# A change to a kernel

A Trainium2 kernel in raw Bass. Each change is traced through the code before it is run; then its result is given, and at the end why.

## The inputs

From the reference program:

~~~python
D_MODEL = 1024
BATCH = 1
SEQ = 1024
DEPTH = 2
DEC_BATCH = 8
DEC_SEQ = 8
PAST_LEN = 512
PAGE_SIZE = 128
N_META = 16
BLOCK = 128
N_EVEN = (DEPTH + 1) // 2
N_ODD = DEPTH // 2
H_A = 8
DH_A = 64
W_A = H_A * DH_A
SB_BIAS_LO = 5.0
SB_BIAS_HI = 9.0
H_B = 8
DH_B = 64
W_B = H_B * DH_B
R_DECAY = 64
R_ICLR = 64
R_GATE = 128
B_COLS = 3 * W_B + R_DECAY + R_ICLR + R_GATE
AB_COLS = 3 * W_A + B_COLS
H_C = 4
DK_C = 128
DV_C = 256
QK_C = H_C * DK_C
V_C = H_C * DV_C
CONV_W = 4
C_COLS = 2 * QK_C + V_C + 2 * H_C + V_C
D_FF = math.ceil(8 * D_MODEL / 3 / 256) * 256
RMS_EPS = 1e-6
GN_EPS = 64e-5
kernel_name = 'sb_rwkv7_mlstm_hybrid_step'
~~~

The reference program's inputs, by name, type and shape:

~~~text
x_prompt: float32 [1, 1024, 1024]
x_sample: float32 [8, 8, 1024]
cache_k: float32 [1, 40, 128, 8, 64]
cache_v: float32 [1, 40, 128, 8, 64]
page_table: int32 [8, 4]
state_wkv: float32 [1, 8, 8, 64, 64]
state_shift: float32 [1, 8, 1792]
state_mlstm_c: float32 [1, 8, 4, 128, 256]
state_mlstm_n: float32 [1, 8, 4, 128]
state_mlstm_m: float32 [1, 8, 4]
state_conv: float32 [1, 8, 3, 1024]
meta_tokens: float32 [16, 1024]
g_mix_pre: float32 [2, 1024]
g_mix_post: float32 [2, 1024]
g_ffn_pre: float32 [2, 1024]
g_ffn_post: float32 [2, 1024]
w_in_ab: float32 [1, 1024, 3328]
w_out_ab: float32 [1, 1024, 1024]
sb_bias: float32 [1, 8]
rwkv_mu: float32 [1, 1792]
rwkv_w0: float32 [1, 512]
rwkv_w_decay_up: float32 [1, 64, 512]
rwkv_a0: float32 [1, 512]
rwkv_w_iclr_up: float32 [1, 64, 512]
rwkv_w_gate_up: float32 [1, 128, 512]
rwkv_k_k: float32 [1, 512]
rwkv_k_a: float32 [1, 512]
rwkv_r_k: float32 [1, 512]
rwkv_ln_w: float32 [1, 512]
rwkv_ln_b: float32 [1, 512]
w_in_c: float32 [1, 1024, 3080]
conv_w: float32 [1, 4, 1024]
conv_b: float32 [1, 1024]
mlstm_b_i: float32 [1, 4]
mlstm_b_f: float32 [1, 4]
mlstm_norm_w: float32 [1, 1024]
w_out_c: float32 [1, 1024, 1024]
w_ffn_gate: float32 [2, 1024, 2816]
w_ffn_up: float32 [2, 1024, 2816]
w_ffn_down: float32 [2, 2816, 1024]
~~~

## The kernel

This version passes the check below. Parts that the changes do not touch are left out, as marked.

~~~python
from contextlib import ExitStack
from itertools import accumulate
from math import exp
import concourse.bass as bass
from concourse import mybir
ALU = mybir.AluOpType
ACT = mybir.ActivationFunctionType
F32 = mybir.dt.float32
F32R = mybir.dt.float32r
I32 = mybir.dt.int32
ds = bass.ds
P = 128
D_MODEL = 1024
KT = D_MODEL // P
N_META, SEQ = 16, 1024
TP = N_META + SEQ
NSEQ, LSEQ = 8, 8
TS = NSEQ * LSEQ
T = TP + TS
NCH = 3
CW = T // NCH
NH, DH = 8, 64
NPAIR = NH // 2
B_TILES = 14
# ... lines 25 to 28 left out
RMS_EPS, GN_EPS = 1e-6, 64e-5
# ... lines 30 to 32 left out
TILES = [(0, N_META)] + [(N_META + P * j, P) for j in range(SEQ // P)] + [(TP, TS)]
def chunk(c):
    return slice(c * CW, (c + 1) * CW)
class Stage:
    def __init__(self, nc, name):
        self.nc, self.name, self.ctx, self.semaphores = nc, name, ExitStack(), []
# ... lines 39 to 50 left out
        for sem in self.semaphores:
            self.nc.release_semaphore(sem)
        return done
    def sb(self, name, shape, dt=F32):
        return self.ctx.enter_context(self.nc.sbuf_tensor(f"{self.name}_{name}", shape, dt))
    def sem(self, name):
        self.semaphores.append(self.nc.alloc_semaphore(name=f"{self.name}_{name}"))
        return self.semaphores[-1]
    def sems(self, name, n):
        return [self.sem(f"{name}{k}") for k in range(n)]
    def pool_dma_sem(self, name):
        return self.nc.alloc_semaphore(name=f"{self.name}_{name}")
    def block(self):
        return self.ctx.enter_context(self.nc.Block())
EXP_LN_SET = 6
def load_exp_ln(nc, act):
    act.add_instruction(mybir.InstLoadActFuncSet(act_func_set_id=EXP_LN_SET, name=nc.get_next_instruction_name(),
                                                 engine=mybir.EngineType.Activation))
class Steps:
    def __init__(self, *names):
        self.names = names
        self.at = {n: k for k, n in enumerate(names)}
        assert len(self.at) == len(names)
    def __call__(self, name, i=0):
        return i * len(self.names) + (self.at[name] + 2)
    def before(self, i):
# ... lines 77 to 83 stand in the diff
        ("earlier", 1.0, 0.0, ALU.is_gt, -1, 1),
# ... lines 85 to 93 stand in the diff
                pool.memset(c[name][:, :], value).then_inc(filled, 1)
            pool.memset(c["ones"][:, :], 1.0).then_inc(filled, 1)
            pool.memset(c["neg_ones"][:, :], -1.0).then_inc(filled, 1)
            pool.memset(c["pair_ones"][:, :], 0.0).then_inc(filled, 1)
            pool.wait_ge(filled, len(built) + 3)
# ... lines 99 to 106 left out
            pool.affine_select(out=same, in_=c["ones"][0:TS, 0:TS].rearrange("r (b t) -> r b t", t=LSEQ),
                               compare_op=ALU.is_ge, fill=0.0, base=0, pattern=[[-LSEQ, NSEQ], [0, LSEQ]],
                               channel_multiplier=1).then_inc(made, 1)
            pool.wait_ge(made, len(built) + 3)
            pool.affine_select(out=same, in_=same, compare_op=ALU.is_ge, fill=0.0, base=LSEQ - 1,
                               pattern=[[LSEQ, NSEQ], [0, LSEQ]], channel_multiplier=-1).then_inc(made, 1)
            pool.wait_ge(made, len(built) + 4)
            for m in ("earlier", "up_to", "later_row"):
# ... lines 115 to 237 stand in the diff
        self.eps, self.eps_set = s.sb("sum_eps", [P, 1]), s.sem("sum_eps_set")
        self.squared, self.added, self.summed = s.sem("y_squared"), s.sem("y_sq_added"), s.sem("y_summed")
        self.weighed, self.log_done, self.exp_done, self.rstd_done = (s.sem(n) for n in
                                                                      ("y_weighed", "y_log", "y_exp", "y_rstd"))
    def on_pool(self, pool):
        pool.memset(self.eps[:, :], RMS_EPS).then_inc(self.eps_set, 1)
    def on_tensor(self, pe):
        for ch in range(NCH):
            pe.wait_ge(self.added, (KT - 1) * NCH - (NCH - 1 - ch))
            pe.matmul(self.banks(ch), self.c["ones"][:, :], self.ysum[:, chunk(ch)], start=True, stop=True
                      ).then_inc(self.summed, 1)
    def on_act(self, act):
        act.wait_ge(self.eps_set, 1)
        for ch in range(NCH):
# ... lines 252 to 276 left out
class Added:
    def __init__(self, src, y, rstd, post, pre, hi, lo):
        self.src, self.y, self.rstd, self.post, self.pre, self.hi, self.lo = src, y, rstd, post, pre, hi, lo
    def enter(self, s, c, bank):
        self.c, self.bank = c, bank
        self.eps, self.eps_set = s.sb("x_eps", [P, 1]), s.sem("x_eps_set")
        self.scaled, self.added = s.sem("y_scaled"), s.sem("x_added")
        self.hi_done, self.lo_done, self.sq_done = s.sem("x_hi_done"), s.sem("x_lo_done"), s.sem("x_sq_done")
        self.summed, self.log_done, self.rstd_done = s.sem("x_summed"), s.sem("x_log"), s.sem("x_rstd")
        self.order = [(ch, k) for ch in range(NCH) for k in range(KT)]
    def on_pool(self, pool):
        pool.memset(self.eps[:, :], RMS_EPS).then_inc(self.eps_set, 1)
    def on_act(self, act, between):
# ... lines 290 to 292 left out
        def root(ch):
            at = self.rstd[:, chunk(ch)]
            act.wait_ge(self.summed, ch + 1)
            act.activation(at, self.bank, ACT.Ln, bias=self.eps[:, 0:1], scale=1.0 / D_MODEL).then_inc(self.log_done, 1)
            act.wait_ge(self.log_done, ch + 1)
            act.activation(at, at, ACT.Exp, scale=-0.5).then_inc(self.rstd_done, 1)
        LAG = 3
        act.wait_ge(self.eps_set, 1)
        for n, (ch, k) in enumerate(self.order):
# ... lines 302 to 344 left out
def three_passes(pe, out, w_hi, w_lo, x_hi, x_lo, first, last):
    pe.matmul(out, w_hi, x_hi, start=first, stop=False)
    pe.matmul(out, w_hi, x_lo, start=False, stop=False)
    return pe.matmul(out, w_lo, x_hi, start=False, stop=last)
def project_qkv(nc, name, c, x, w, store, edge, conv_w, conv_b, conv_state, conv_in):
# ... lines 350 to 352 left out
    W = PAD + TP + NSEQ * SEQ_W
# ... lines 354 to 356 left out
        w_raw = s.sb("w_raw", [P, 2, KT, P])
        w_hi, w_lo = s.sb("w_hi", [P, 2, KT, P], F32R), s.sb("w_lo", [P, 2, KT, P], F32R)
# ... lines 359 to 361 left out
        ps = s.ctx.enter_context(nc.psum_tensor(f"{name}_ps", [P, 2, 3, 512], F32))
        sum_ps = s.ctx.enter_context(nc.psum_tensor(f"{name}_sum_ps", [P, 512], F32))
        conv_ps = s.ctx.enter_context(nc.psum_tensor(f"{name}_conv_ps", [P, 512], F32))
        raw_in, hi_done, lo_done = s.sems("raw_in", 2), s.sems("hi_done", 2), s.sems("lo_done", 2)
        unit_done, copied = s.sems("unit_done", 2), s.sems("copied", 2)
# ... lines 367 to 371 left out
        hi, lo = x.hi, x.lo
        x.enter(s, c, sum_ps[:, 0:CW])
        w_tiles = w.rearrange("(k p) n -> p k n", p=P)
        samples_at = PAD + TP
        block = s.block()
# ... lines 377 to 380 left out
            def load(i, p):
                sp.dma_start(w_raw[:, p, :, :], w_tiles[:, :, ds(i * 256 + p * P, P)]).then_inc(raw_in[p], 16)
# ... lines 383 to 396 left out
            def split(i, p):
                act.wait_ge(raw_in[p], (i + 1) * 16)
                act.wait_ge(unit_done[p], i * 3 + 1)
                act.activation(w_hi[:, p, :, :], w_raw[:, p, :, :], ACT.Copy).then_inc(hi_done[p], 1)
# ... lines 401 to 438 left out
            def split(i, p):
                dve.wait_ge(hi_done[p], i + 1)
                dve.tensor_tensor(w_lo[:, p, :, :], w_raw[:, p, :, :], w_hi[:, p, :, :].bitcast(F32),
                                  ALU.subtract).then_inc(lo_done[p], 1)
# ... lines 443 to 539 left out
def project_heads(nc, name, c, hi, lo, w, mix, rstd, move=None):
    n = KT // 2
    with Stage(nc, name) as s:
        w_raw = s.sb("w_raw", [P, 2, KT, P])
        w_hi, w_lo = s.sb("w_hi", [P, 2, KT, P], F32R), s.sb("w_lo", [P, 2, KT, P], F32R)
        ysum, sq = s.sb("ysum", [P, T]), s.sb("sq", [P, 2, T])
        ps = s.ctx.enter_context(nc.psum_tensor(f"{name}_ps", [P, 2, 3, 512], F32))
        raw_in, hi_done, lo_done = s.sems("raw_in", 2), s.sems("hi_done", 2), s.sems("lo_done", 2)
        unit_done, copied = s.sems("unit_done", 2), s.sems("copied", 2)
        x_hi_done, x_lo_done, moved = s.sem("x_hi_done"), s.sem("x_lo_done"), s.sem("moved")
        sums = Sums(s, c, ysum, rstd, lambda ch: ps[:, 0, ch, 0:CW])
        w_tiles = w.rearrange("(k p) n -> p k n", p=P)
        units = [(u // 2, u % 2) for u in range(KT)]
        block = s.block()
# ... lines 554 to 564 left out
        def _(pool):
            sums.on_pool(pool)
        @block.scalar
        def _(act):
            def split(u):
                i, p = units[u]
                act.wait_ge(raw_in[p], (i + 1) * 16)
                if i:
                    act.wait_ge(unit_done[p], i * 3)
                act.activation(w_hi[:, p, :, :], w_raw[:, p, :, :], ACT.Copy).then_inc(hi_done[p], 1)
# ... lines 575 to 598 left out
            def split(u):
                i, p = units[u]
                dve.wait_ge(hi_done[p], i + 1)
                dve.tensor_tensor(w_lo[:, p, :, :], w_raw[:, p, :, :], w_hi[:, p, :, :].bitcast(F32),
                                  ALU.subtract).then_inc(lo_done[p], 1)
# ... lines 604 to 645 left out
def ffn(nc, name, c, x, w_gate, w_up, w_down, acc):
    with Stage(nc, name) as s:
        w_raw = s.sb("w_raw", [P, 2, KT, P])
        w_hi, w_lo = s.sb("w_hi", [P, 3, KT, P], F32R), s.sb("w_lo", [P, 3, KT, P], F32R)
        gate, h = s.sb("gate", [P, NCH, CW]), s.sb("h", [P, NCH, CW])
        h_hi, h_lo = s.sb("h_hi", [P, 2, T], F32R), s.sb("h_lo", [P, 2, T], F32R)
        ps = s.ctx.enter_context(nc.psum_tensor(f"{name}_ps", [P, 8, 512], F32))
        SLABS = 6
        raw_in, w_hi_done, w_lo_done = s.sems("raw_in", SLABS), s.sems("w_hi_done", SLABS), s.sems("w_lo_done", SLABS)
# ... lines 655 to 661 left out
        hi, lo = x.hi, x.lo
        x.enter(s, c, ps[:, 7, 0:CW])
        ysum = w_raw[:, :, :, :].rearrange("p x k n -> p (x k n)")[:, 0:T]
        sums = Sums(s, c, ysum, x.rstd, lambda ch: ps[:, ch, 0:CW], by=h)
        tiles = {0: w_gate.rearrange("(k p) n -> p k n", p=P), 1: w_up.rearrange("(k p) n -> p k n", p=P)}
        block = s.block()
# ... lines 668 to 676 left out
        def _(pool):
            x.on_pool(pool)
            sums.on_pool(pool)
        @block.scalar
        def _(act):
            def split(i, m):
                act.wait_ge(raw_in[m], (i + 1) * 16)
                done, per_pass, value = slot_free[m]
                act.wait_ge(done, i * per_pass + (value + 1))
                act.activation(w_hi[:, m % 3, :, :], w_raw[:, m % 2, :, :], ACT.Copy).then_inc(w_hi_done[m], 1)
# ... lines 687 to 730 left out
            def split(i, m):
                dve.wait_ge(w_hi_done[m], i + 1)
                dve.tensor_tensor(w_lo[:, m % 3, :, :], w_raw[:, m % 2, :, :], w_hi[:, m % 3, :, :].bitcast(F32),
                                  ALU.subtract).then_inc(w_lo_done[m], 1)
# ... lines 735 to 866 left out
def store_added(nc, c, xT, y, rstd, post, o):
    with Stage(nc, "store") as s:
        y_out = s.sb("y_out", [P, 2, D_MODEL])
        ps = s.ctx.enter_context(nc.psum_tensor("store_ps", [P, 8, 512], F32))
        scaled, added = s.sem("scaled"), s.sem("added")
        turned, copied, stored = s.sem("turned"), s.sem("copied"), s.sems("stored", 2)
        block = s.block()
        dst = [o["y_prompt"][0, P * j:P * j + P, :] for j in range(SEQ // P)] \
# ... lines 875 to 906 left out
        def _(act):
            for n, (_, rows) in enumerate(TILES[1:]):
                if n >= 2:
                    act.wait_ge(stored[n % 2], 16 * (n // 2))
                for half in range(2):
                    u = 2 * n + half
                    act.wait_ge(turned, u + 1)
                    act.activation(y_out[0:rows, n % 2, half * 512:half * 512 + 512], ps[0:rows, u % 8, :], ACT.Copy
                                   ).then_inc(copied, 1)
        @block.sync
        def _(sp):
            n_tiles = len(TILES) - 1
            for n, (_, rows) in enumerate(TILES[1:]):
                sp.wait_ge(copied, 2 * n + 2)
# ... lines 921 to 946 stand in the diff
        ps = s.ctx.enter_context(nc.psum_tensor(f"{name}_ps", [P, n, P], F32))
        turned, copied, stored = s.sem("turned"), s.sem("copied"), s.sem("stored")
        block = s.block()
        @block.tensor
        def _(pe):
            for k in range(n):
                pe.transpose(ps[0:rows, k, :], src[:, k, :], c["ident"][:, :]).then_inc(turned, 1)
        @block.vector
        def _(dve):
            dve.wait_ge(turned, n)
            dve.tensor_copy(out[:, :], ps[0:rows, :, :].rearrange("r k n -> r (k n)")).then_inc(copied, 1)
        @block.sync
        def _(sp):
            sp.wait_ge(copied, 1)
# ... lines 961 to 971 stand in the diff
    EXTRAS.append([(f"vT{ch}", f"bonus{ch}") for ch in range(NCH)])
    bank_of = {EXTRAS[j][ch][0]: (NCH * j + ch) % 2 for j in range(5) for ch in range(NCH)}
# ... lines 974 to 990 left out
    PE, ACTS, DVE = Steps(*extra_order), Steps(*act_n), Steps(*dve_n)
    evicted_by = {n: (DVE, f"norm_max{n[4]}") if n[:4] == "norm" else (DVE, n) if n[:5] == "bonus" else
# ... lines 993 to 999 stand in the diff
        k_tok, v_tok = s.sb("k_tok", [P, len(TILES), P]), s.sb("v_tok", [P, len(TILES), P])
        up_w, gate_w = s.sb("up_w", [P, P]), s.sb("gate_w", [P, P])
# ... lines 1002 to 1007 left out
        al_ro, be_ka, raw, norm = xT[:, 0:2, :], xT[:, 2:4, :], xT[:, 4:7, :], xT[:, 7, :]
        log_w, iclr, gate, cum = (mix[:, k, :] for k in range(4))
# ... lines 1010 to 1016 stand in the diff
        pe_done, act_done, dve_done = s.sem("pe_done"), s.sem("act_done"), s.sem("dve_done")
# ... lines 1018 to 1024 stand in the diff
        def vec(name):
# ... lines 1026 to 1042 stand in the diff
                    sp.dma_start(pars[:, k, :], vec(name)).then_inc(params_in, 16)
                for k in range(3):
                    sp.dma_start(pars[:, MU_R + k, :], vec("rwkv_mu")[:, 4 * k:4 * k + 4]).then_inc(params_in, 16)
# ... lines 1046 to 1049 left out
            for i in range(NPAIR):
                for j in range(1, 6):
                    load(nth(i, j), j % 2, slice((i + COLS[j]) * P, (i + COLS[j] + 1) * P))
                load(nth(i, 6), 0, slice((i + COLS[0] + 1) * P, (i + COLS[0] + 2) * P))
                if i + 1 < NPAIR:
                    sp.wait_ge(pe_done, PE("gate2", i))
# ... lines 1056 to 1062 stand in the diff
            pool.sem_inc(saved, 1)
            def store(dst, src, done=stored):
                pool.dma_start(dst, src).then_inc(done, 16)
# ... lines 1066 to 1091 left out
        def _(pe):
            def unit_chunk(u, slot, ch):
                for k in range(KT):
                    mm = three_passes(pe, ps[:, slot, ch, in_bank], w_hi[:, slot, k, :], w_lo[:, slot, k, :],
                                      hi[:, k, chunk(ch)], lo[:, k, chunk(ch)], k == 0, k == KT - 1)
                mm.then_inc(unit_done[slot], 1)
            def small_product(i, name, w, moving):
                ch, bank = int(name[-1]), bank_of[name]
                pe.matmul(extra[:, bank, in_bank], w, moving[:, chunk(ch)], start=True, stop=True).then_inc(pe_done, 1)
            def turn(name, src):
                q, bank = int(name[-1]), bank_of[name]
# ... lines 1103 to 1114 left out
            def extra_product(i, name):
# ... lines 1116 to 1136 left out
                elif what == "kT":
                    if ch == 0:
                        pe.wait_ge(copied[1], (nth(i, 3) + 1) * 3)
                    turn(name, out_sb[:, 1, :])
                else:
# ... lines 1142 to 1160 stand in the diff
                    pe.wait_ge(lo_done[slot], u + 1)
                    pe.wait_ge(copied[slot], u * 3)
# ... lines 1163 to 1167 left out
        def _(act):
            def step(ins):
                ins.then_inc(act_done, 1)
            def split(u, slot):
                act.wait_ge(raw_in[slot], (u + 1) * 16)
                act.wait_ge(unit_done[slot], u * 3)
                act.activation(w_hi[:, slot, :, :], w_raw[:, slot, :, :], ACT.Copy).then_inc(hi_done[slot], 1)
# ... lines 1175 to 1181 left out
            def first_split(slot):
                act.wait_ge(raw_in[slot], 16)
                act.activation(w_hi[:, slot, :, :], w_raw[:, slot, :, :], ACT.Copy).then_inc(hi_done[slot], 1)
# ... lines 1185 to 1187 left out
            def tokens(i, name, dst):
                q, bank = int(name[-1]), bank_of[name]
                act.wait_ge(pe_done, PE(name, i))
                if q < 2:
                    step(act.activation(dst[:, 4 * q:4 * q + 4, :], extra[:, bank, :].rearrange("r (k n) -> r k n", n=P),
                                        ACT.Copy))
                else:
# ... lines 1195 to 1204 stand in the diff
                if slot == 0:
                    split(1, 0)
                copy_edge(0, slot, slice(at, at + 1))
# ... lines 1208 to 1259 left out
        def _(dve):
            def step(ins):
                ins.then_inc(dve_done, 1)
            def split(u, slot):
                dve.wait_ge(hi_done[slot], u + 1)
                dve.tensor_tensor(w_lo[:, slot, :, :], w_raw[:, slot, :, :], w_hi[:, slot, :, :].bitcast(F32),
                                  ALU.subtract).then_inc(lo_done[slot], 1)
# ... lines 1267 to 1274 left out
                                         ).then_inc(done, 1)
            def mixed(i, k, u, slot, before):
                dve.wait_ge(copied[slot], (u + 1) * 3)
# ... lines 1278 to 1287 stand in the diff
            shifted(low_rank[:, :], out_sb[:, 0, :], mu2[:, 0:1], slice(12, 13), once_dve, 0)
            dve.wait_ge(copied[1], 3)
            dve.wait_ge(once_dve, 4)
            shifted(gate_in[:, :], out_sb[:, 1, :], mu2[:, 1:2], slice(13, 14), once_dve, 4)
            dve.tensor_scalar(pars[:, KEEP, :], pars[:, K_A, :], -1.0, 1.0, ALU.mult, ALU.add).then_inc(once_dve, 1)
# ... lines 1293 to 1361 left out
class FirstPair:
    def __init__(self, nc, ctx, prep):
        self.prep = prep
        self.al_ro, self.be_ka, self.v_feat = (
            ctx.enter_context(nc.sbuf_tensor(f"ahead_{name}", shape, F32))
            for name, shape in (("al_ro", [P, 2, 2, T]), ("be_ka", [P, 2, 2, T]), ("v_feat", [P, 2, T])))
        self.loaded = [nc.alloc_semaphore(name=f"ahead_loaded{slot}") for slot in range(2)]
    def of_pair(self, i, k, n):
        return self.prep[(i * 6 + k) * P:(i * 6 + k + n) * P, :].rearrange("(x p) t -> p x t", p=P)
    def load(self, sp, i):
        sp.dma_start(self.be_ka[:, i % 2, :, :], self.of_pair(i, 2, 2)).then_inc(self.loaded[i % 2], 16)
        sp.dma_start(self.al_ro[:, i % 2, :, :], self.of_pair(i, 0, 2)).then_inc(self.loaded[i % 2], 16)
        sp.dma_start(self.v_feat[:, i % 2:i % 2 + 1, :], self.of_pair(i, 4, 1)).then_inc(self.loaded[i % 2], 16)
def attention_sample(nc, c, proj, v_new, cache_k, cache_v, page_table, bias, mix, block_drams, ahead,
                     edge, shift_prompt, shift_sample):
    W = NSEQ * NH * LSEQ
    with Stage(nc, "atts") as s:
        q, k_new = s.sb("q", [P, NPAIR, TS]), s.sb("k_new", [P, NPAIR, TS])
        q_diag = s.sb("q_diag", [P, NPAIR, NSEQ, 2, LSEQ])
        WIN = 2 * NH * LSEQ
# ... lines 1382 to 1392 left out
        sum_ps = s.ctx.enter_context(nc.psum_tensor("atts_sum_ps", [P, W], F32))
# ... lines 1394 to 1400 left out
        turned, kT_done = s.sem("turned"), s.sem("kT_done")
        EDGES = (8, B_TILES - 8)
        shift_out = s.sb("shift_out", [NSEQ + 1, EDGES[0] * P])
        shift_ps = s.ctx.enter_context(nc.psum_tensor("atts_shift_ps", [P, EDGES[0], P], F32))
        edges_turned, edges_copied, edges_stored = s.sem("edges_turned"), s.sem("edges_copied"), s.pool_dma_sem("edges_stored")
        edges_saved = s.sem("edges_saved")
        z_mm, z_scaled, z_capped, exp_done, log_done, sp_max = (
            s.sem(n) for n in ("z_mm", "z_scaled", "z_capped", "exp_done", "log_done", "sp_max"))
# ... lines 1409 to 1411 left out
        block = s.block()
# ... lines 1413 to 1629 left out
BLOCK = 16
# ... lines 1631 to 1634 left out
        half = size // 2
# ... lines 1636 to 1658 left out
        rows = BLOCK - 1 - k
        of = scratch[:, 0:rows * k].rearrange("z (i j) -> z i j", j=k)
# ... lines 1661 to 1668 left out
BLOCKS = 4 * P // BLOCK
# ... lines 1670 to 1672 left out
def attention_and_rwkv(nc, c, a, o, qk_in, v_tokens, bias, early, carry, mix, strict_d, t_d, u_d):
    PARTS = [[9, 0], [1, 2], [3, 4], [5, 6], [7, 8]]
    NT, NG = len(TILES), len(PARTS)
    SAMPLE, LAST = 9, 8
# ... lines 1677 to 1691 left out
        tiles = groups[g]
# ... lines 1693 to 1708 left out
        tiles = []
        for N in groups[g - 1]:
# ... lines 1711 to 1714 left out
    at = r_steps.index(("strict", 1)) + 1
# ... lines 1716 to 1728 left out
        at = r_steps.index(("s", NT * i + LAST)) + 1
# ... lines 1730 to 1743 left out
    first = [n == 0 or steps[n - 1][7] for n in range(NS)]
# ... lines 1745 to 1818 left out
    PE, ACTS, DVE = Steps(*pe_n), Steps(*act_n), Steps(*dve_n)
# ... lines 1820 to 1836 left out
        blocks, turned = s.sb("blocks", [BLOCKS, BLOCK * BLOCK]), s.sb("turned", [BLOCKS, BLOCK * BLOCK])
# ... lines 1838 to 1848 left out
        ps = s.ctx.enter_context(nc.psum_tensor("rwkv_ps", [P, 5, 512], F32))
# ... lines 1850 to 1855 left out
        sp_, later, w = s.sb("sp", [P, 2, G]), s.sb("later", [P, 3, G]), s.sb("w", [P, 2, G])
        att = s.ctx.enter_context(nc.psum_tensor("attp_ps", [P, 3, G], F32))
        Z, LOG, O = 0, 1, 2
        in_bank = slice(0, CW)
        bias_in, q_loaded, k_loaded, v_loaded = s.sem("bias_in"), s.sems("q_loaded", 2), s.sems("k_loaded", 2), s.sems("v_loaded", 2)
        z_mm, z_scaled, z_capped, exp_done, log_done = (s.sem(n) for n in
                                                        ("z_mm", "z_scaled", "z_capped", "exp_done", "log_done"))
        sp_done, summed, later_mm = (s.sem(n) for n in ("sp_done", "summed", "later_mm"))
# ... lines 1864 to 1871 left out
        block = s.block()
# ... lines 1873 to 1979 left out
            pool.tensor_scalar(not_earlier[:, :], c["earlier"][:, :], BIG, -BIG, ALU.mult, ALU.add).then_inc(once_zero, 1)
# ... lines 1981 to 2480 left out
                step(dve.scalar_tensor_tensor(out=state[:, :], in0=moved_in, scalar=scale, in1=c["pair_ones"][:, :],
                                              op0=ALU.mult, op1=ALU.mult))
# ... lines 2483 to 2599 left out
    DVE = Steps(*dve_n)
    hi, lo = x.hi, x.lo
    with Stage(nc, "og") as s:
        w_raw = s.sb("w_raw", [P, 2, KT, P])
        w_hi, w_lo = s.sb("w_hi", [P, 2, KT, P], F32R), s.sb("w_lo", [P, 2, KT, P], F32R)
        out_sb = s.sb("out_sb", [P, 2, T])
        g_all, g_in = s.sb("g_all", [P, KT, 64]), s.sb("g_in", [P, KT, 2 * HC])
# ... lines 2607 to 2612 left out
        bias = s.sb("bias", [HC, 2])
# ... lines 2614 to 2631 left out
            def load(u):
                i, p = units[u]
                if i:
                    sp.wait_ge(w_lo_done[p], i)
                sp.dma_start(w_raw[:, p, :, :], tiles[:, :, u * P:u * P + P]).then_inc(raw_in[p], 16)
# ... lines 2637 to 2723 left out
            def split(u):
                i, p = units[u]
                act.wait_ge(raw_in[p], (i + 1) * 16)
                if i:
                    act.wait_ge(unit_done[p], i * 3)
                act.activation(w_hi[:, p, :, :], w_raw[:, p, :, :], ACT.Copy).then_inc(w_hi_done[p], 1)
# ... lines 2730 to 2770 left out
            def split(u):
                i, p = units[u]
                dve.wait_ge(w_hi_done[p], i + 1)
                dve.tensor_tensor(w_lo[:, p, :, :], w_raw[:, p, :, :], w_hi[:, p, :, :].bitcast(F32), ALU.subtract
                                  ).then_inc(w_lo_done[p], 1)
# ... lines 2776 to 3362 left out
def program(nc, a, o):
    dram = lambda name, shape: nc.dram_tensor(name, shape, F32).ap()
    qk_ab, prep = dram("qk_ab", [2 * NPAIR * P, T]), dram("rwkv_prep", [NPAIR * 6 * P, T])
# ... lines 3366 to 3368 left out
    with ExitStack() as whole:
        def sb(ctx, name, shape, dt=F32):
            return ctx.enter_context(nc.sbuf_tensor(name, shape, dt))
        c = {n: sb(whole, n, [P, P]) for n in CONSTANTS} | {n: sb(whole, n, [TS, TS]) for n in SAMPLE_CONSTANTS}
        mix = sb(whole, "mix", [P, KT, T])
        gains = sb(whole, "gains", [P, 2 * len(GAINS), KT])
# ... lines 3375 to 3383 stand in the diff
            with ExitStack() as ctx:
                hi, lo = parts(ctx, f"heads{layer}")
                project_heads(nc, f"out{layer}", c, hi, lo, w_out, mix, rstd, move=move)
            with ExitStack() as ctx:
                hi, lo = parts(ctx, f"ffn_in{layer}")
# ... lines 3389 to 3405 stand in the diff
                             a["cache_v"][0], a["page_table"], a["sb_bias"], mix, block_drams, ahead,
                             edge, o["shift_prompt"][0], o["shift_sample"][0])
            attention_and_rwkv(nc, c, a, o, qk_ab, v_tokens, a["sb_bias"], ahead, carry, mix, *block_drams)
        xT = sb(whole, "xT", [P, KT, T])
        rstd = sb(whole, "rstd", [P, T])
        output_and_ffn(0, a["w_out_ab"][0], xT, rstd, move=(xT[:, :, :], x_dram))
        with ExitStack() as layer:
            edge = sb(layer, "conv_edge", [P, QK_TILES, NSEQ + 1, CONV_W - 1])
# ... lines 3414 to 3418 left out
            with ExitStack() as ctx:
                hi, lo = parts(ctx, "pre1")
# ... lines 3421 to 3459 left out
~~~

## The check

Each version is built for the chip and then run in the instruction-level simulator with its race detector on. The run must end, and the outputs must be finite and agree with the reference within bounds. A version can fail by a data race, a semaphore race, a deadlock, NaN or inf, wrong values, a read of memory that it has not written, or a refusal by the build. The simulator fills memory that was never written with NaN and refuses most reads of bytes that still belong to an earlier tile.

## Change 1, to the kernel above

~~~diff
--- before.py
+++ after.py
@@ -77,7 +77,10 @@
         return i * len(self.names) + 1
 def part_waits(engine, parted):
     engine.sem_inc(parted, 1)
-def constants(nc, c):
+CONSTANTS = ("ident", "neg_tri", "earlier", "up_to", "later_row", "ones", "neg_ones", "pair_ones")
+SAMPLE_CONSTANTS = ("same_seq", "same_seq_earlier", "same_seq_up_to", "same_seq_later_row")
+GAINS = ("g_mix_pre", "g_mix_post", "g_ffn_pre", "g_ffn_post")
+def load_tokens(nc, c, a, xT, gains, rstd, shift_in, first_weights):
     built = [
         ("ident", 0.0, 1.0, ALU.not_equal, 1, -1),
         ("neg_tri", -1.0, 0.0, ALU.is_ge, 1, -1),
@@ -85,9 +88,35 @@
         ("up_to", 1.0, 0.0, ALU.is_ge, -1, 1),
         ("later_row", 1.0, 0.0, ALU.is_gt, 1, -1),
     ]
-    with Stage(nc, "const") as s:
-        filled, made = s.sem("filled"), s.sem("made")
+    N = len(TILES)
+    LAST_OF = [max(n for n, (at, _) in enumerate(TILES) if at < (ch + 1) * CW) for ch in range(NCH)]
+    with Stage(nc, "load") as s:
+        x_in, shift_src = s.sb("x_in", [P, N, D_MODEL]), s.sb("shift_src", [NSEQ, B_TILES * P])
+        sq, ysum, eps = s.sb("sq", [P, 2, KT, P]), s.sb("ysum", [P, T]), s.sb("eps", [P, 1])
+        ps = s.ctx.enter_context(nc.psum_tensor("load_ps", [P, 3, KT, P], F32))
+        sum_ps = s.ctx.enter_context(nc.psum_tensor("load_sum_ps", [P, 512], F32))
+        shift_ps = s.ctx.enter_context(nc.psum_tensor("load_shift_ps", [P, 512], F32))
+        shift_turns = shift_ps[:, 0:B_TILES * NSEQ].rearrange("p (k b) -> p k b", b=NSEQ)
+        filled, made, eps_set = s.sem("filled"), s.sem("made"), s.sem("eps_set")
+        loaded, shift_loaded, gains_in = s.sems("loaded", N), s.sem("shift_loaded"), s.sem("gains_in")
+        turned, low_copied, high_copied, squared = (s.sem(k) for k in ("turned", "low_copied", "high_copied", "squared"))
+        halved, added, summed, log_done, rstd_done = (s.sem(k) for k in ("halved", "added", "summed", "log_done", "rstd_done"))
+        shift_turned, shift_copied = s.sem("shift_turned"), s.sem("shift_copied")
         block = s.block()
+        src = ([a["meta_tokens"]] + [a["x_prompt"][0, P * j:P * j + P, :] for j in range(SEQ // P)]
+               + [a["x_sample"].rearrange("s t d -> (s t) d")])
+        @block.sync
+        def _(sp):
+            for n, (_, rows) in enumerate(TILES):
+                sp.dma_start(x_in[0:rows, n, :], src[n]).then_inc(loaded[n], 16)
+            sp.dma_start(shift_src[:, :], a["state_shift"][0]).then_inc(shift_loaded, 16)
+            first_weights(sp)
+            with nc.allow_non_contiguous_dma("columns of gains"):
+                for k, name in enumerate(GAINS):
+                    for layer in range(2):
+                        sp.dma_start(gains[:, 2 * k + layer, :], a[name][layer].rearrange("(k p) -> p k", p=P)
+                                     ).then_inc(gains_in, 16)
+            sp.wait_ge(gains_in, 16 * 2 * len(GAINS))
         @block.gpsimd
         def _(pool):
             for n, (name, value, _, _, _, _) in enumerate(built):
@@ -115,123 +144,96 @@
                 pool.tensor_tensor(c["same_seq_" + m][:, :], c["same_seq"][:, :], c[m][0:TS, 0:TS], ALU.mult
                                    ).then_inc(made, 1)
             pool.wait_ge(made, len(built) + 7)
-CONSTANTS = ("ident", "neg_tri", "earlier", "up_to", "later_row", "ones", "neg_ones", "pair_ones")
-SAMPLE_CONSTANTS = ("same_seq", "same_seq_earlier", "same_seq_up_to", "same_seq_later_row")
-GAINS = ("g_mix_pre", "g_mix_post", "g_ffn_pre", "g_ffn_post")
-def load_tokens(nc, c, a, xT, gains):
-    with Stage(nc, "load") as s:
-        x_in = s.sb("x_in", [P, 2, D_MODEL])
-        loaded, turned, copied, gains_in = s.sems("loaded", 2), s.sem("turned"), s.sem("copied"), s.sem("gains_in")
-        ps = s.ctx.enter_context(nc.psum_tensor("load_ps", [P, 8, 512], F32))
-        block = s.block()
-        src = ([a["meta_tokens"]] + [a["x_prompt"][0, P * j:P * j + P, :] for j in range(SEQ // P)]
-               + [a["x_sample"].rearrange("s t d -> (s t) d")])
-        @block.sync
-        def _(sp):
-            for n, (_, rows) in enumerate(TILES):
-                if n >= 2:
-                    sp.wait_ge(turned, 2 * (n - 1))
-                sp.dma_start(x_in[0:rows, n % 2, :], src[n]).then_inc(loaded[n % 2], 16)
-            with nc.allow_non_contiguous_dma("columns of gains"):
-                for k, name in enumerate(GAINS):
-                    for layer in range(2):
-                        sp.dma_start(gains[:, 2 * k + layer, :], a[name][layer].rearrange("(k p) -> p k", p=P)
-                                     ).then_inc(gains_in, 16)
-            sp.wait_ge(gains_in, 16 * 2 * len(GAINS))
+            pool.memset(eps[:, :], RMS_EPS).then_inc(eps_set, 1)
         @block.tensor
         def _(pe):
+            def total(ch):
+                pe.wait_ge(added, LAST_OF[ch] + 1)
+                if ch:
+                    pe.wait_ge(log_done, ch)
+                pe.matmul(sum_ps[:, 0:CW], c["ones"][:, :], ysum[:, chunk(ch)], start=True, stop=True).then_inc(summed, 1)
+            pe.wait_ge(made, 1)
             for n, (_, rows) in enumerate(TILES):
-                pe.wait_ge(loaded[n % 2], 16 * (n // 2 + 1))
-                for half in range(2):
-                    bank = (2 * n + half) % 8
-                    if 2 * n + half >= 8:
-                        pe.wait_ge(copied, 2 * n + half - 7)
-                    for k in range(4):
-                        t = pe.transpose(ps[:, bank, k * P:k * P + rows],
-                                         x_in[0:rows, n % 2, (4 * half + k) * P:(4 * half + k + 1) * P],
-                                         c["ident"][0:rows, 0:rows])
-                    t.then_inc(turned, 1)
+                pe.wait_ge(loaded[n], 16)
+                if n >= 3:
+                    pe.wait_ge(low_copied, n - 2)
+                    pe.wait_ge(high_copied, n - 2)
+                for k in range(KT):
+                    mm = pe.transpose(ps[:, n % 3, k, 0:rows], x_in[0:rows, n, k * P:k * P + P], c["ident"][0:rows, 0:rows])
+                mm.then_inc(turned, 1)
+                if n == LAST_OF[0] + 3:
+                    pe.wait_ge(filled, len(built) + 3)
+                    total(0)
+            total(1)
+            pe.wait_ge(shift_loaded, 16)
+            for k in range(B_TILES):
+                mm = pe.transpose(shift_turns[:, k, :], shift_src[:, k * P:k * P + P], c["ident"][0:NSEQ, 0:NSEQ])
+            mm.then_inc(shift_turned, 1)
+            total(2)
+        @block.scalar
+        def _(act):
+            def root(ch):
+                at = rstd[:, chunk(ch)]
+                act.wait_ge(summed, ch + 1)
+                act.activation(at, sum_ps[:, 0:CW], ACT.Ln, bias=eps[:, 0:1], scale=1.0 / D_MODEL).then_inc(log_done, 1)
+                act.wait_ge(log_done, ch + 1)
+                act.activation(at, at, ACT.Exp, scale=-0.5).then_inc(rstd_done, 1)
+            load_exp_ln(nc, act)
+            act.wait_ge(eps_set, 1)
+            for n, (at, rows) in enumerate(TILES):
+                act.wait_ge(turned, n + 1)
+                act.activation(xT[:, KT // 2:KT, at:at + rows], ps[:, n % 3, KT // 2:KT, 0:rows], ACT.Copy).then_inc(high_copied, 1)
+                act.wait_ge(low_copied, n + 1)
+                act.wait_ge(high_copied, n + 1)
+                if n >= 2:
+                    act.wait_ge(added, n - 1)
+                act.activation(sq[:, n % 2, :, 0:rows], xT[:, :, at:at + rows], ACT.Square).then_inc(squared, 1)
+                if n == LAST_OF[0] + 4:
+                    root(0)
+            root(1)
+            root(2)
         @block.vector
         def _(dve):
+            def add_squares(n):
+                at, rows = TILES[n]
+                v = sq[:, n % 2, :, 0:rows]
+                dve.wait_ge(squared, n + 1)
+                dve.tensor_tensor(v[:, 0:4], v[:, 0:4], v[:, 4:8], ALU.add).then_inc(halved, 1)
+                dve.wait_ge(halved, 2 * n + 1)
+                dve.tensor_tensor(v[:, 0:2], v[:, 0:2], v[:, 2:4], ALU.add).then_inc(halved, 1)
+                dve.wait_ge(halved, 2 * n + 2)
+                dve.tensor_tensor(ysum[:, at:at + rows].unsqueeze(1), v[:, 0:1], v[:, 1:2], ALU.add).then_inc(added, 1)
             for n, (at, rows) in enumerate(TILES):
-                for half in range(2):
-                    bank = (2 * n + half) % 8
-                    dve.wait_ge(turned, 2 * n + half + 1)
-                    dve.tensor_copy(xT[:, 4 * half:4 * half + 4, at:at + rows],
-                                    ps[:, bank, :].rearrange("p (k t) -> p k t", k=4)[:, :, 0:rows]
-                                    ).then_inc(copied, 1)
+                dve.wait_ge(turned, n + 1)
+                dve.tensor_copy(xT[:, 0:KT // 2, at:at + rows], ps[:, n % 3, 0:KT // 2, 0:rows]).then_inc(low_copied, 1)
+                if n:
+                    add_squares(n - 1)
+            add_squares(N - 1)
+            dve.wait_ge(shift_turned, 1)
+            dve.tensor_copy(shift_in[:, :, :], shift_turns).then_inc(shift_copied, 1)
 class Operand:
     def __init__(self, src, gain, hi, lo, scratch):
-        self.src, self.gain, self.hi, self.lo, self.scratch = src, gain, hi, lo, scratch
+        self.src, self.gain, self.hi, self.lo = src, gain, hi, lo
         self.rstd, self.y = scratch[:, 1, :], scratch[:, 2:4, :]
-    def enter(self, s, c, banks):
-        self.nc, self.c, self.banks = s.nc, c, banks
-        self.hi_done, self.lo_done = s.sem("x_hi_done"), s.sem("x_lo_done")
-        if self.gain is not None:
-            self.g, self.eps = s.sb("gain", [P, KT]), s.sb("eps", [P, 1])
-            self.g_in, self.eps_set, self.sq_done, self.added = (s.sem(n) for n in
-                                                                 ("gain_in", "eps_set", "sq_done", "sq_added"))
-            self.summed, self.log_done, self.rstd_done, self.scaled = (s.sem(n) for n in
-                                                                       ("sq_summed", "log_done", "rstd_done", "scaled"))
-    def on_sync(self, sp):
-        if self.gain is not None:
-            with self.nc.allow_non_contiguous_dma("a column of gains"):
-                sp.dma_start(self.g[:, :], self.gain.rearrange("(k p) -> p k", p=P)).then_inc(self.g_in, 16)
-    def on_pool(self, pool):
-        if self.gain is not None:
-            pool.memset(self.eps[:, :], RMS_EPS).then_inc(self.eps_set, 1)
-    def squares_on_act(self, act):
-        if self.gain is not None:
-            load_exp_ln(self.nc, act)
-            for k in range(KT):
-                act.activation(self.scratch[:, k, :], self.src[:, k, :], ACT.Square).then_inc(self.sq_done, 1)
-    def parts_on_act(self, act):
-        plain = self.gain is None
-        if not plain:
-            act.wait_ge(self.eps_set, 1)
-            for ch in range(NCH):
-                act.wait_ge(self.summed, ch + 1)
-                act.activation(self.rstd[:, chunk(ch)], self.banks(ch), ACT.Ln, bias=self.eps[:, 0:1],
-                               scale=1.0 / D_MODEL).then_inc(self.log_done, 1)
-            for ch in range(NCH):
-                act.wait_ge(self.log_done, ch + 1)
-                act.activation(self.rstd[:, chunk(ch)], self.rstd[:, chunk(ch)], ACT.Exp, scale=-0.5
-                               ).then_inc(self.rstd_done, 1)
+    def enter(self, s):
+        self.hi_done, self.lo_done, self.scaled = s.sem("x_hi_done"), s.sem("x_lo_done"), s.sem("x_scaled")
+    def parts_on_act(self, act, between):
         for k in range(KT):
-            if not plain:
-                act.wait_ge(self.scaled, k + 1)
-            act.activation(self.hi[:, k, :], self.src[:, k, :] if plain else self.y[:, k % 2, :], ACT.Copy
-                           ).then_inc(self.hi_done, 1)
-    def on_tensor(self, pe):
-        if self.gain is not None:
-            pe.wait_ge(self.added, KT - 1)
-            for ch in range(NCH):
-                pe.matmul(self.banks(ch), self.c["ones"][:, :], self.scratch[:, 0, chunk(ch)], start=True, stop=True
-                          ).then_inc(self.summed, 1)
-    def sum_on_dve(self, dve):
-        if self.gain is not None:
-            for k in range(1, KT):
-                dve.wait_ge(self.sq_done, k + 1)
-                if k > 1:
-                    dve.wait_ge(self.added, k - 1)
-                dve.tensor_tensor(self.scratch[:, 0, :], self.scratch[:, 0, :], self.scratch[:, k, :], ALU.add
-                                  ).then_inc(self.added, 1)
-    def parts_on_dve(self, dve):
-        plain = self.gain is None
-        if not plain:
-            dve.wait_ge(self.g_in, 16)
-            dve.wait_ge(self.rstd_done, NCH)
+            act.wait_ge(self.scaled, k + 1)
+            act.activation(self.hi[:, k, :], self.y[:, k % 2, :], ACT.Copy).then_inc(self.hi_done, 1)
+            between(k)
+    def parts_on_dve(self, dve, between):
         for k in range(KT + 1):
-            if not plain and k < KT:
+            if k < KT:
                 if k >= 2:
                     dve.wait_ge(self.lo_done, k - 1)
-                dve.scalar_tensor_tensor(out=self.y[:, k % 2, :], in0=self.src[:, k, :], scalar=self.g[:, k:k + 1],
+                dve.scalar_tensor_tensor(out=self.y[:, k % 2, :], in0=self.src[:, k, :], scalar=self.gain[:, k:k + 1],
                                          in1=self.rstd, op0=ALU.mult, op1=ALU.mult).then_inc(self.scaled, 1)
+            between(k)
             if k:
                 dve.wait_ge(self.hi_done, k)
-                y = self.src[:, k - 1, :] if plain else self.y[:, (k - 1) % 2, :]
-                dve.tensor_tensor(self.lo[:, k - 1, :], y, self.hi[:, k - 1, :].bitcast(F32), ALU.subtract
-                                  ).then_inc(self.lo_done, 1)
+                dve.tensor_tensor(self.lo[:, k - 1, :], self.y[:, (k - 1) % 2, :], self.hi[:, k - 1, :].bitcast(F32),
+                                  ALU.subtract).then_inc(self.lo_done, 1)
 class Sums:
     def __init__(self, s, c, ysum, rstd, banks, by=None):
         self.c, self.ysum, self.rstd, self.banks, self.by = c, ysum, rstd, banks, by
@@ -921,26 +923,6 @@
                 sp.dma_start(dst[n], y_out[0:rows, n % 2, :]).then_inc(stored[n % 2], 16)
             for q in range(2):
                 sp.wait_ge(stored[q], 16 * ((n_tiles - q + 1) // 2))
-def rows_to_features(nc, name, c, pieces, n, rows, dst):
-    with Stage(nc, name) as s:
-        src = s.sb("src", [P, n * P])
-        ps = s.ctx.enter_context(nc.psum_tensor(f"{name}_ps", [P, n, P], F32))
-        loaded, turned, copied = s.sem("loaded"), s.sem("turned"), s.sem("copied")
-        block = s.block()
-        @block.sync
-        def _(sp):
-            for at, piece in pieces:
-                sp.dma_start(src[at:at + piece.shape[0], :], piece).then_inc(loaded, 16)
-        @block.tensor
-        def _(pe):
-            pe.wait_ge(loaded, 16 * len(pieces))
-            for k in range(n):
-                pe.transpose(ps[:, k, 0:rows], src[0:rows, k * P:k * P + P], c["ident"][0:rows, 0:rows]
-                             ).then_inc(turned, 1)
-        @block.vector
-        def _(dve):
-            dve.wait_ge(turned, n)
-            dve.tensor_copy(dst[:, :, :], ps[:, :, 0:rows]).then_inc(copied, 1)
 def features_to_rows(nc, name, c, src, n, rows, pieces):
     with Stage(nc, name) as s:
         out = s.sb("out", [rows, n * P])
@@ -961,11 +943,19 @@
             for at, piece in pieces:
                 sp.dma_start(piece, out[at:at + piece.shape[0], :]).then_inc(stored, 16)
             sp.wait_ge(stored, 16 * len(pieces))
-def project_and_prepare(nc, c, a, o, x, xT, x_dram, qk_out, prep, edge, shift_in, carry, mix):
+class FirstWeights:
+    LOW, GATE_IN = 24, 25
+    def __init__(self, nc, ctx, w):
+        self.tiles = w.rearrange("(k p) n -> p k n", p=P)
+        self.raw = ctx.enter_context(nc.sbuf_tensor("first_w_raw", [P, 2, KT, P], F32))
+        self.loaded = [nc.alloc_semaphore(name=f"first_w_in{slot}") for slot in range(2)]
+    def load(self, sp):
+        for slot, tile in enumerate((self.LOW, self.GATE_IN)):
+            sp.dma_start(self.raw[:, slot, :, :], self.tiles[:, :, tile * P:tile * P + P]).then_inc(self.loaded[slot], 16)
+def project_and_prepare(nc, c, a, o, x, xT, x_dram, qk_out, prep, edge, shift_in, carry, mix, first):
     COLS = (12, 16, 20, 4, 8, 0)
     MID = P // 2 - 1
-    LOW, GATE_IN = 24, 25
-    w_tiles = a["w_in_ab"][0].rearrange("(k p) n -> p k n", p=P)
+    w_tiles, w_raw, raw_in = first.tiles, first.raw, first.loaded
     ends = slice(TP - LSEQ, T)
     full = TILES[1:-1]
     EXTRAS = [[(f"{what}{ch}",) for ch in range(NCH)] for what in ("decay", "iclr", "gate", "norm", "kT")]
@@ -993,7 +983,6 @@
                   (ACTS, "kT2s") if n == "kT2" else (ACTS, "vT2s") if n == "vT2" else (ACTS, n) for n in extra_order}
     STORES = 10
     with Stage(nc, "ab") as s:
-        w_raw = s.sb("w_raw", [P, 2, KT, P])
         w_hi, w_lo = s.sb("w_hi", [P, 2, KT, P], F32R), s.sb("w_lo", [P, 2, KT, P], F32R)
         out_sb = s.sb("out_sb", [P, 2, T])
         low_rank, gate_in, tmp = s.sb("low_rank", [P, T]), s.sb("gate_in", [P, T]), s.sb("tmp", [P, T])
@@ -1010,7 +999,7 @@
         ps = s.ctx.enter_context(nc.psum_tensor("ab_ps", [P, 2, 3, 512], F32))
         extra = s.ctx.enter_context(nc.psum_tensor("prep_ps", [P, 2, 512], F32))
         in_bank = slice(0, CW)
-        raw_in, hi_done, lo_done = s.sems("raw_in", 2), s.sems("hi_done", 2), s.sems("lo_done", 2)
+        hi_done, lo_done = s.sems("hi_done", 2), s.sems("lo_done", 2)
         unit_done, copied = s.sems("unit_done", 2), s.sems("copied", 2)
         moved, params_in, up_in = s.sem("moved"), s.sem("params_in"), s.sem("up_in")
         once_pool, once_dve, once_act, edge_done = s.sem("once_pool"), s.sem("once_dve"), s.sem("once_act"), s.sem("edge_done")
@@ -1018,7 +1007,7 @@
         saved = s.sem("saved")
         k_stored, stored = s.pool_dma_sem("k_stored"), s.pool_dma_sem("stored")
         hi, lo = x.hi, x.lo
-        x.enter(s, c, lambda ch: ps[:, 1, ch, in_bank])
+        x.enter(s)
         block = s.block()
         def nth(i, j):
             return i * 3 + (1 + j // 2)
@@ -1026,17 +1015,13 @@
             return a[name][0].rearrange("(k p) -> p k", p=P)
         @block.sync
         def _(sp):
-            x.on_sync(sp)
             def load(u, slot, tile):
-                if u is not None:
-                    sp.wait_ge(lo_done[slot], u)
+                sp.wait_ge(lo_done[slot], u)
                 sp.dma_start(w_raw[:, slot, :, :], w_tiles[:, :, tile]).then_inc(raw_in[slot], 16)
             def load_up(to):
                 sp.dma_start(up_w[0:64, :], a["rwkv_w_decay_up"][0][:, to]).then_inc(up_in, 16)
                 sp.dma_start(up_w[64:128, :], a["rwkv_w_iclr_up"][0][:, to]).then_inc(up_in, 16)
                 sp.dma_start(gate_w[:, :], a["rwkv_w_gate_up"][0][:, to]).then_inc(up_in, 16)
-            load(None, 0, slice(LOW * P, LOW * P + P))
-            load(None, 1, slice(GATE_IN * P, GATE_IN * P + P))
             with nc.allow_non_contiguous_dma("columns of parameters"):
                 for k, name in ((W0, "rwkv_w0"), (A0, "rwkv_a0"), (K_K, "rwkv_k_k"), (K_A, "rwkv_k_a"),
                                 (R_K, "rwkv_r_k"), (LN_B, "rwkv_ln_b")):
@@ -1056,7 +1041,6 @@
                     load_up(slice((i + 1) * P, (i + 2) * P))
         @block.gpsimd
         def _(pool):
-            x.on_pool(pool)
             pool.memset(reset[:, :], 1.0).then_inc(once_pool, 1)
             pool.wait_ge(once_pool, 1)
             pool.memset(reset[:, 0:TS:LSEQ], 0.0).then_inc(once_pool, 1)
@@ -1142,19 +1126,17 @@
                     if ch == 0:
                         pe.wait_ge(copied[0], (nth(i, 4) + 1) * 3)
                     turn(name, out_sb[:, 0, :])
-            x.on_tensor(pe)
             pe.sem_inc(pe_done, 1)
-            pe.wait_ge(lo_done[0], 1)
             for k in range(KT):
                 pe.wait_ge(x.lo_done, k + 1)
-                for ch in range(NCH):
-                    mm = three_passes(pe, ps[:, 0, ch, in_bank], w_hi[:, 0, k, :], w_lo[:, 0, k, :],
-                                      hi[:, k, chunk(ch)], lo[:, k, chunk(ch)], k == 0, k == KT - 1)
-                    if k == KT - 1:
-                        mm.then_inc(unit_done[0], 1)
-            pe.wait_ge(lo_done[1], 1)
-            for ch in range(NCH):
-                unit_chunk(0, 1, ch)
+                for slot in range(2):
+                    if k == 0:
+                        pe.wait_ge(lo_done[slot], 1)
+                    for ch in range(NCH):
+                        mm = three_passes(pe, ps[:, slot, ch, in_bank], w_hi[:, slot, k, :], w_lo[:, slot, k, :],
+                                          hi[:, k, chunk(ch)], lo[:, k, chunk(ch)], k == 0, k == KT - 1)
+                        if k == KT - 1:
+                            mm.then_inc(unit_done[slot], 1)
             with pe.Fori(0, NPAIR) as i:
                 for j in range(6):
                     u, slot = nth(i, j), j % 2
@@ -1195,10 +1177,8 @@
                     for k, rows in ((0, N_META), (1, TS)):
                         step(act.activation(dst[0:rows, 8 + k, :], extra[0:rows, bank, k * P:k * P + P], ACT.Copy))
             act.sem_inc(act_done, 1)
-            x.squares_on_act(act)
             first_split(0)
-            x.parts_on_act(act)
-            first_split(1)
+            x.parts_on_act(act, lambda k: first_split(1) if k == 0 else None)
             for slot, at in ((0, 12), (1, 13)):
                 for ch in range(NCH):
                     copy_out(0, slot, ch)
@@ -1278,10 +1258,7 @@
                 dve.wait_ge(dve_done, before)
                 shifted(raw[:, k, :], out_sb[:, slot, :], par[:, MU_R + k, :], ds(i + 4 * k, 1), dve_done, before)
             dve.sem_inc(dve_done, 1)
-            x.sum_on_dve(dve)
-            split(0, 0)
-            x.parts_on_dve(dve)
-            split(0, 1)
+            x.parts_on_dve(dve, lambda k: split(0, k) if k < 2 else None)
             dve.wait_ge(params_in, 160)
             split(1, 0)
             dve.wait_ge(copied[0], 3)
@@ -3375,9 +3352,6 @@
         def gain(name, layer):
             return gains[:, 2 * GAINS.index(name) + layer, :]
         x_dram = dram("x_saved", [D_MODEL, T]).rearrange("(k p) t -> p k t", p=P)
-        def operand(ctx, name, src, gain):
-            hi, lo = sb(ctx, f"{name}_hi", [P, KT, T], F32R), sb(ctx, f"{name}_lo", [P, KT, T], F32R)
-            return Operand(src, gain, hi, lo, mix)
         def parts(ctx, name):
             return sb(ctx, f"{name}_hi", [P, KT, T], F32R), sb(ctx, f"{name}_lo", [P, KT, T], F32R)
         def output_and_ffn(layer, w_out, xT, rstd, move=None):
@@ -3389,17 +3363,17 @@
                 x = Added(xT, mix, rstd, gain("g_mix_post", layer), gain("g_ffn_pre", layer), hi, lo)
                 ffn(nc, f"ffn{layer}", c, x, a["w_ffn_gate"][layer], a["w_ffn_up"][layer],
                     a["w_ffn_down"][layer], mix)
-        constants(nc, c)
         with ExitStack() as layer:
             carry = sb(layer, "carry", [P, NPAIR, 17])
             edge = sb(layer, "shift_edge", [P, B_TILES, NSEQ + 1])
             with ExitStack() as ctx:
                 shift_in = sb(ctx, "shift_in", [P, B_TILES, NSEQ])
-                rows_to_features(nc, "shift_in", c, [(0, a["state_shift"][0])], B_TILES, NSEQ, shift_in)
+                first = FirstWeights(nc, ctx, a["w_in_ab"][0])
                 xT = sb(ctx, "xT0", [P, KT, T])
-                load_tokens(nc, c, a, xT, gains)
-                x = operand(ctx, "pre0", xT, a["g_mix_pre"][0])
-                project_and_prepare(nc, c, a, o, x, xT, x_dram, qk_ab, prep, edge, shift_in, carry, mix)
+                load_tokens(nc, c, a, xT, gains, mix[:, 1, :], shift_in, first.load)
+                hi, lo = parts(ctx, "pre0")
+                x = Operand(xT, gain("g_mix_pre", 0), hi, lo, mix)
+                project_and_prepare(nc, c, a, o, x, xT, x_dram, qk_ab, prep, edge, shift_in, carry, mix, first)
             v_tokens = o["v_prompt"][0, 0].rearrange("t h d -> t (h d)")
             ahead = FirstPair(nc, layer, prep)
             attention_sample(nc, c, qk_ab, o["v_sample"][0].rearrange("b t h d -> (b t) (h d)"), a["cache_k"][0],
~~~

### Trace

1. The diff, hunk by hunk.
- `constants` is merged into `load_tokens`. New SBUF: `x_in` [P,10,1024], `shift_src`, `sq`, `ysum`, `eps`. New PSUM: `ps` [P,3,8,128], `sum_ps`, `shift_ps`. One `loaded` semaphore per tile.
- New PE, ACT and DVE bodies: transposes, squares, sums, `rstd`, the shift transpose. `Operand` loses its statistics and gains `between`.
- `rows_to_features` is removed.
- `FirstWeights` owns `w_raw` and `raw_in`; its two loads are issued in the load stage.
- Stage "ab": `x.enter(s)`, the first loads and `x.on_*` removed, the first PE unit interleaves both slots, and the ACT and DVE splits move.
- `program`: `rstd` is `mix[:, 1, :]`, the gain comes from `gains`, and `parts` runs after the load stage.

2. Constants. T = 1104, CW = 368, N = 10. Tiles start at 0, 16, 144, 272, 400, 528, 656, 784, 912, 1040. `LAST_OF`: at<368 gives 3, at<736 gives 6, at<1104 gives 9. Chunk 0 ends inside tile 3 (272..399), and `added >= 4` covers tiles 0 to 3. Chunk 1 needs tiles 3 to 6, met by `added >= 7`. Chunk 2 waits for `added >= 10`.

3. Space. PSUM: `ps` is 3×8×128×4 = 12 KiB, six banks; `sum_ps` and `shift_ps` take one each, eight in all. Slot s uses bank 2s for k 0..3 and bank 2s+1 for k 4..7. SBUF in load: `x_in` 40960, `shift_src` 7168, `sq` 8192, `ysum` 4416, `xT` and `mix` 35328 each, `first_w_raw` 8192, constants about 5 KiB. That is near 145 KB, far from the limit, since `hi` and `lo` come afterwards. In "ab", `w_raw` only moves out of the stage at the same size.

4. Bank conflict between DVE and ACT? Both wait `turned >= n+1`. DVE reads `ps[:, n%3, 0:4]` (bank 2s), ACT reads `4:8` (bank 2s+1): different banks. The Trainium skill, "PSUM — Partial Sum Buffer", states that matmuls complete in program order, so `turned` on the eighth transpose covers all eight. Reuse: n=3 waits both copies `>= 1` (tile 0, slot 0); n=9 waits `>= 7` (tile 6, slot 0). Each transpose writes 128 fp32 at most inside one bank.

5. Constants read by PE. `pe.wait_ge(made, 1)` stands for `ident`, the first entry of `built`. The lines that build it are left out; the printed wait `made >= len(built) + 3` after the first `same` select fits five selects, two further steps and that select, each adding 1. `pe.wait_ge(filled, 8)` precedes `total(0)` and covers `ones`: five fills plus three equals 8. `total(1)` and `total(2)` follow that wait on the same queue.

6. `sq` and `ysum`. The square for n waits `low_copied`, `high_copied >= n+1`, and for n≥2 `added >= n-1`, the last add of tile n−2, which read `sq[n%2]`. The two halving adds of n−2 finished before it through `halved >= 2n+1`, `2n+2` waits. Indices: 0:4 += 4:8, 0:2 += 2:4, then 0+1 into `ysum`: all eight k. Only columns `0:rows` are read, all written by the square. Both inputs start at partition 0. The tiles cover `ysum` columns 0..1103 without a gap.

7. Deadlock in the load stage? DVE order: copy(n), then add(n−1). ACT square(n) needs add(n−2), issued after copy(n−1), which needs square(n−2) only. PE at n=6 runs `total(0)` needing add(3), issued after copy(4), with `turned >= 5` already given. ACT `root(0)` comes after square(7), needing `turned >= 8`; PE reaches tile 7 needing copies `>= 5`, done. After tile 9, `total(1)` needs `added >= 7` and `log_done >= 1` from `root(0)`. `eps_set` comes at the end of the Pool body, which waits only on its own semaphores in the printed lines. `total(2)` needs add(9), issued before DVE's `shift_turned` wait, and `log_done >= 2` from `root(1)`. No cycle forms.

8. `log_done` is raised only by Ln, one per root, so `total(ch)` overwrites `sum_ps` after the Ln of ch−1 has read it. Exp waits `log_done >= ch+1` for its in-place read. `shift_ps` is read once, after `shift_turned`; 14×8 = 112 columns fit the bank. `state_shift[0]` goes to 8 rows of 1792 columns, as the removed call loaded it.

9. Stage boundary. `rstd_done` and `shift_copied` are not waited inside the stage; `rstd`, `shift_in` and `xT` are read in "ab". The `Stage` exit lines are left out. Gains are closed by `sp.wait_ge(gains_in, 128)`. The `first_w_in` DMAs cross the boundary, with semaphores allocated outside the stage and the buffer allocated before it. `first_split` waits `raw_in[slot] >= 16`; later loads wait `lo_done[slot] >= u` before adding 16, so u=1 reaches 32 with one DMA in flight per semaphore.

10. Operand. `rstd` is `mix[:,1]`, written by `root`; `gain` index 0 is `g_mix_pre` layer 0, laid out `(k p) -> p k`. `y[k%2]` is rewritten after `lo_done >= k-1`, which itself followed `hi_done >= k-1`. DVE order: scale(0), split(0,0), scale(1), split(0,1), lo(0), scale(2). ACT order: first_split(0), hi(0), first_split(1), hi(1). split(0,1) needs first_split(1), after hi(0), after scale(0): satisfied. `first_split` has no `unit_done` wait and is the first writer of `w_hi`. The removed waits `params_in`-free `g_in` and `rstd_done` guarded data now made a stage earlier. The `dve.wait_ge(params_in, 160)` is unchanged.

11. Interleaved first unit. Six banks, slot×ch, each opened by `start` at k=0 and closed at k=7; no two groups share a bank. `lo_done[slot] >= 1` is waited at k=0, and it follows `hi_done[slot]`. `unit_done[0]` reaches 3, then `unit_done[1]` reaches 3, the counts as before. ACT `copy_out(0,0,ch)` reads slot-0 banks while PE writes slot-1 banks. `ps[:,1]` no longer holds the sums, so no earlier reader exists. `split(1, 0)` on ACT waits `unit_done[0] >= 3` before rewriting `w_hi[0]`.

12. Removed table load. `squares_on_act` carried `load_exp_ln` in "ab"; it now runs in the load stage. The Trainium skill, "ScalarE: Activation LUTs", says a missing function gives wrong values without a fault, and that copy is in every set. Between the load and "ab" only Copy, Square, Ln and Exp are issued, and no other load is printed, so set 6 stays active as at the old position. The old code ran Square after loading the same set, and the page does not name square in any table set, so its membership is only likely from that build.

13. Weighing. No count, bank or buffer in the printed lines fails. The riskiest new access is the read of `w_raw` in "ab" from a DMA issued a stage earlier, closed by `act.wait_ge(raw_in[slot], 16)`; next is PE's use of `ident` behind `made >= 1`. The forecast is a pass.

Verdict before the run: it passes the check (chance of passing: 80 in 100).

### Result

The version passed the check. It also gave the right result on a Trainium2 chip.

## Why change 1 passed

A near version failed with a data race:

~~~text
PsumBankConflict: PSUM bank conflict (core 0): Activation READ(load_ps) and the earlier DVE READ(load_ps) both use PSUM bank 0, partitions 0-31, and nothing orders them: the earlier instruction is DVE instruction #1 and engine Activation is only synchronized with DVE instructions through #0.
Prior Instruction I-301 : DVE TensorCopy wait:S[load_turned]>=1 out=[dt.float32@xT0_set:[[8832, 128], [1104, 4], [1, 16]]] in=[dt.float32@load_ps_set:[[3072, 128], [128, 4], [1, 16]]]  update:S[load_low_copied]++1
[cut]
~~~

From that version to this one:

~~~diff
--- before.py
+++ after.py
@@ -159,5 +159,4 @@
                     pe.wait_ge(low_copied, n - 2)
                     pe.wait_ge(high_copied, n - 2)
-                    pe.wait_ge(squared, n - 2)
                 for k in range(KT):
                     mm = pe.transpose(ps[:, n % 3, k, 0:rows], x_in[0:rows, n, k * P:k * P + P], c["ident"][0:rows, 0:rows])
@@ -185,7 +184,9 @@
                 act.wait_ge(turned, n + 1)
                 act.activation(xT[:, KT // 2:KT, at:at + rows], ps[:, n % 3, KT // 2:KT, 0:rows], ACT.Copy).then_inc(high_copied, 1)
+                act.wait_ge(low_copied, n + 1)
+                act.wait_ge(high_copied, n + 1)
                 if n >= 2:
                     act.wait_ge(added, n - 1)
-                act.activation(sq[:, n % 2, :, 0:rows], ps[:, n % 3, :, 0:rows], ACT.Square).then_inc(squared, 1)
+                act.activation(sq[:, n % 2, :, 0:rows], xT[:, :, at:at + rows], ACT.Square).then_inc(squared, 1)
                 if n == LAST_OF[0] + 4:
                     root(0)
~~~

The tightest place is the split eviction of `load_ps`. A slot is 8×128×4 = 4096 bytes, two banks; slot 0 holds k 0..3 in bank 0 and k 4..7 in bank 1. After `turned >= n + 1` DVE copies `0:KT // 2` and ACT copies `KT // 2:KT`, so each engine has a bank to itself.

The deciding rule comes from the Trainium skill, "PSUM — Partial Sum Buffer": two engines on one bank and quadrant at once collide, read against read included, and colliding readers mostly get wrong data.

The line that keeps it right is the Square's source, `xT[:, :, at:at + rows]`, in SBUF, behind `act.wait_ge(low_copied, n + 1)` and `act.wait_ge(high_copied, n + 1)`.

The near version squared `ps[:, n % 3, :, 0:rows]`, all eight k, so ACT also read bank 0, and none of its waits at n=0 involved DVE. The message shows this: `I-301`, the DVE `TensorCopy` of tile 0 (16 columns, 4 k), is unordered with an Activation read of bank 0, partitions 0-31. The ACT instruction is cut off; it can only be the Square, since the one other ACT read of `load_ps`, the copy, reads bank 1 for tile 0. With the Square off PSUM, PE's `squared >= n - 2` wait is unneeded: the two copy waits cover every reader of the slot.

The trace in hindsight. Step 4 placed the DVE and ACT copies in different banks, which the near version did too; step 6 covered the Square's waits on `low_copied` and `high_copied`.

Step 12 is right that ACT issues only Copy, Square, Ln and Exp in the load stage, but unsupported in "so set 6 stays active as at the old position": ACT lines of "ab" before `first_split(0)` are left out, so this does not follow from printed code.

Steps 5 (`ident` behind `made >= 1`) and 9 (`Stage` exit ordering `rstd`, `shift_in`, `xT`) rested on left-out lines, and step 12 guessed that Square is in set 6. The simulator pass settles 5 and 9 for the check; the correct chip result settles Square's value on that run.

To carry over. When a change splits the eviction of a PSUM tile between ScalarE and VectorE, list the banks read by every instruction of both engines, not only the two copies; a further read of a shared bank and quadrant has to be ordered against the other engine's access, for example by a wait on the other engine, or take its source from SBUF.
